# Cross-attention memory path: transposed copy taken from the host, split without PSUM banks, and row statistics computed once for both layers

A Trainium2 kernel in raw Bass, reviewed for correctness before it was run.

## The reference

~~~python
import math
import jax
import jax.numpy as jnp
from jax import lax
import numpy as np
D_MODEL = 2048
BATCH = 1
SEQ = 256
DEPTH = 2
CHUNK = 64
Q_BLOCK = 128
N_MEM = 256
MAX_OFFSET = 4096
H_A = 4
DK_A = 64
DV_A = 2 * DK_A
H_B = 6
D_B = 128
FORGET_BIAS_CENTRE = 2.0
H_C = 6
Q_LORA = 512
KV_LORA = 256
D_NOPE = 64
D_ROPE = 32
DV_C = 128
ROPE_THETA = 10000.0
D_MIX = H_A * DV_A + H_B * D_B + H_C * DV_C
SPLIT_SIZES = (H_A * 2 * DK_A, H_A * 2 * DK_A, H_A * DV_A,
               H_B * D_B, H_B * D_B, H_B * D_B, H_B,
               Q_LORA, KV_LORA, D_ROPE)
D_IN = 2 * H_A * 2 * DK_A + H_A * DV_A + 3 * H_B * D_B + H_B + Q_LORA + KV_LORA + D_ROPE
N_BUCKETS = 32
MAX_DISTANCE = 512
H_X = 4
D_X = 128
D_FF = 4096
CONV_W = 3
EPS = 1e-6
NEG_INF = -1e30
kernel_name = "hymba_style_diff_fox_mla_streaming_trunk"
def _split_points():
    pts, acc = [], 0
    for s in SPLIT_SIZES[:-1]:
        acc += s
        pts.append(acc)
    return pts
def rms(x):
    xf = x.astype(jnp.float32)
    return (xf * lax.rsqrt(jnp.mean(xf * xf, axis=-1, keepdims=True) + EPS)).astype(x.dtype)
def rmsnorm(x, g):
    return rms(x) * g.astype(x.dtype)
def rope_angles(positions, dtype):
    inv = ROPE_THETA ** (-jnp.arange(0, D_ROPE, 2, dtype=jnp.float32) / D_ROPE)
    ang = positions.astype(jnp.float32)[..., None] * inv
    return jnp.cos(ang).astype(dtype), jnp.sin(ang).astype(dtype)
def apply_rope(t, cos, sin):
    t1, t2 = t[..., :D_ROPE // 2], t[..., D_ROPE // 2:]
    return jnp.concatenate([t1 * cos - t2 * sin, t2 * cos + t1 * sin], axis=-1)
def t5_bucket(rel):
    half = N_BUCKETS // 2
    max_exact = half // 2
    ret = jnp.where(rel > 0, half, 0)
    n = jnp.abs(rel)
    nf = jnp.maximum(n, 1).astype(jnp.float32)
    large = max_exact + (jnp.log(nf / max_exact) / math.log(MAX_DISTANCE / max_exact)
                         * (half - max_exact)).astype(jnp.int32)
    large = jnp.minimum(large, half - 1)
    return ret + jnp.where(n < max_exact, n, large)
def to_blocks(t):
    b, s = t.shape[0], t.shape[1]
    t = t.reshape((b, s // Q_BLOCK, Q_BLOCK) + t.shape[2:])
    return jnp.moveaxis(t, 1, 0)
def from_blocks(t):
    t = jnp.moveaxis(t, 0, 1)
    return t.reshape((t.shape[0], t.shape[1] * t.shape[2]) + t.shape[3:])
def hybrid_mixer(h, positions, rel_bias, w_in, b_forget, lam, lam_init,
                 q_norm, kv_norm, w_uq, w_ukv, head_norm, w_out):
    B, S, _ = h.shape
    f32 = jnp.float32
    qa, ka, va, qb, kb, vb, fb, cq, ckv, kr = jnp.split(h @ w_in, _split_points(), axis=-1)
    qa = qa.reshape(B, S, H_A, 2, DK_A)
    ka = ka.reshape(B, S, H_A, 2, DK_A)
    va = va.reshape(B, S, H_A, DV_A)
    lam = lam.astype(f32)
    lam_val = jnp.exp(jnp.sum(lam[0] * lam[1])) - jnp.exp(jnp.sum(lam[2] * lam[3])) + lam_init
    qb = qb.reshape(B, S, H_B, D_B)
    kb = kb.reshape(B, S, H_B, D_B)
    vb = vb.reshape(B, S, H_B, D_B)
    log_f = jax.nn.log_sigmoid(fb.astype(f32) + b_forget.astype(f32))
    cum_f = jnp.cumsum(log_f, axis=1)
    cum_f_k = jnp.transpose(cum_f, (0, 2, 1))
    cq = rmsnorm(cq, q_norm)
    ckv = rmsnorm(ckv, kv_norm)
    qc = (cq @ w_uq).reshape(B, S, H_C, D_NOPE + D_ROPE)
    kvc = (ckv @ w_ukv).reshape(B, S, H_C, D_NOPE + DV_C)
    qn, qr = qc[..., :D_NOPE], qc[..., D_NOPE:]
    kn, vc = kvc[..., :D_NOPE], kvc[..., D_NOPE:]
    cos, sin = rope_angles(positions, h.dtype)
    qr = apply_rope(qr, cos[:, :, None], sin[:, :, None])
    kr = apply_rope(kr, cos, sin)
    k_idx = jnp.arange(S)
    def attend_block(args):
        blk, qa_b, qb_b, fq_b, qn_b, qr_b, pq_b = args
        q_idx = blk * Q_BLOCK + jnp.arange(Q_BLOCK)
        chunk_ok = (k_idx[None, :] // CHUNK) <= (q_idx[:, None] // CHUNK)
        frame_ok = k_idx[None, :] <= q_idx[:, None]
        bucket = t5_bucket(positions[:, None, :] - pq_b[:, :, None])
        bias = jnp.moveaxis(rel_bias[bucket], -1, 1)[:, :, None].astype(f32)
        s_a = jnp.einsum('bqhmd,bkhmd->bhmqk', qa_b, ka).astype(f32) * DK_A ** -0.5 + bias
        p_a = jax.nn.softmax(jnp.where(chunk_ok, s_a, NEG_INF), axis=-1)
        p_a = p_a[:, :, 0] - lam_val * p_a[:, :, 1]
        o_a = jnp.einsum('bhqk,bkhd->bqhd', p_a.astype(va.dtype), va)
        s_b = (jnp.einsum('bqhd,bkhd->bhqk', qb_b, kb).astype(f32) * D_B ** -0.5
               + jnp.transpose(fq_b, (0, 2, 1))[..., None] - cum_f_k[:, :, None, :])
        p_b = jax.nn.softmax(jnp.where(frame_ok, s_b, NEG_INF), axis=-1)
        o_b = jnp.einsum('bhqk,bkhd->bqhd', p_b.astype(vb.dtype), vb)
        s_c = (jnp.einsum('bqhd,bkhd->bhqk', qn_b, kn)
               + jnp.einsum('bqhr,bkr->bhqk', qr_b, kr)).astype(f32) * (D_NOPE + D_ROPE) ** -0.5
        p_c = jax.nn.softmax(jnp.where(chunk_ok, s_c, NEG_INF), axis=-1)
        o_c = jnp.einsum('bhqk,bkhd->bqhd', p_c.astype(vc.dtype), vc)
        return o_a, o_b, o_c
    n_blk = S // Q_BLOCK
    o_a, o_b, o_c = lax.map(attend_block, (jnp.arange(n_blk), to_blocks(qa), to_blocks(qb),
                                           to_blocks(cum_f), to_blocks(qn), to_blocks(qr),
                                           to_blocks(positions)))
    o_a = rms(from_blocks(o_a)) * (1.0 - lam_init)
    o_b = rms(from_blocks(o_b))
    o_c = rms(from_blocks(o_c))
    o = jnp.concatenate([o_a.reshape(B, S, -1), o_b.reshape(B, S, -1), o_c.reshape(B, S, -1)],
                        axis=-1) * head_norm.astype(h.dtype)
    return o @ w_out
def memory_xattn(h, mem_n, wq, wkv, wo):
    B, S, _ = h.shape
    q = (h @ wq).reshape(B, S, H_X, D_X)
    k, v = jnp.split(mem_n @ wkv, 2, axis=-1)
    k = k.reshape(B, N_MEM, H_X, D_X)
    v = v.reshape(B, N_MEM, H_X, D_X)
    s = jnp.einsum('bqhd,bkhd->bhqk', q, k).astype(jnp.float32) * D_X ** -0.5
    p = jax.nn.softmax(s, axis=-1)
    o = jnp.einsum('bhqk,bkhd->bqhd', p.astype(v.dtype), v).reshape(B, S, H_X * D_X)
    return o @ wo
def conv_ffn(h, w_up, conv_w, conv_b, w_down):
    S = h.shape[1]
    u = h @ w_up
    up = jnp.pad(u, ((0, 0), (CONV_W - 1, 0), (0, 0)))
    c = conv_b.astype(h.dtype)
    for tap in range(CONV_W):
        c = c + up[:, tap:tap + S] * conv_w[tap]
    gate, val = jnp.split(c, 2, axis=-1)
    return (jax.nn.gelu(gate, approximate=True) * val) @ w_down
def setup_inputs(seed: int = 0) -> dict:
    key = jax.random.key(seed)
    ks = jax.random.split(key, 22)
    f32 = jnp.float32
    def nrm(k, shape, scale):
        return jax.random.normal(k, shape, f32) * scale
    def gain(k, shape):
        return 1.0 + 0.05 * jax.random.normal(k, shape, f32)
    x = nrm(ks[0], (BATCH, SEQ, D_MODEL), 1.0)
    mem = nrm(ks[1], (BATCH, N_MEM, D_MODEL), 1.0)
    offset = jax.random.randint(ks[2], (BATCH, 1), 0, MAX_OFFSET, dtype=jnp.int32)
    positions = offset + jnp.arange(SEQ, dtype=jnp.int32)[None, :]
    rel_bias = nrm(ks[3], (N_BUCKETS, H_A), 0.5)
    w_in = nrm(ks[4], (DEPTH, D_MODEL, D_IN), D_MODEL ** -0.5)
    b_forget = FORGET_BIAS_CENTRE + 0.5 * jax.random.normal(ks[5], (DEPTH, H_B), f32)
    lam = nrm(ks[6], (DEPTH, 4, DK_A), 0.1)
    q_norm = gain(ks[7], (DEPTH, Q_LORA))
    kv_norm = gain(ks[8], (DEPTH, KV_LORA))
    w_uq = nrm(ks[9], (DEPTH, Q_LORA, H_C * (D_NOPE + D_ROPE)), Q_LORA ** -0.5)
    w_ukv = nrm(ks[10], (DEPTH, KV_LORA, H_C * (D_NOPE + DV_C)), KV_LORA ** -0.5)
    head_norm = gain(ks[11], (DEPTH, D_MIX))
    w_out = nrm(ks[12], (DEPTH, D_MIX, D_MODEL), D_MIX ** -0.5)
    norm_gains = gain(ks[13], (DEPTH, 6, D_MODEL))
    mem_norm = gain(ks[14], (DEPTH, D_MODEL))
    wq_x = nrm(ks[15], (DEPTH, D_MODEL, H_X * D_X), D_MODEL ** -0.5)
    wkv_x = nrm(ks[16], (DEPTH, D_MODEL, 2 * H_X * D_X), D_MODEL ** -0.5)
    wo_x = nrm(ks[17], (DEPTH, H_X * D_X, D_MODEL), (H_X * D_X) ** -0.5)
    w_up = nrm(ks[18], (DEPTH, D_MODEL, 2 * D_FF), D_MODEL ** -0.5)
    conv_w = nrm(ks[19], (DEPTH, CONV_W, 2 * D_FF), CONV_W ** -0.5)
    conv_b = nrm(ks[20], (DEPTH, 2 * D_FF), 0.02)
    w_down = nrm(ks[21], (DEPTH, D_FF, D_MODEL), D_FF ** -0.5)
    return {"x": x, "mem": mem, "positions": positions, "rel_bias": rel_bias,
            "w_in": w_in, "b_forget": b_forget, "lam": lam, "q_norm": q_norm,
            "kv_norm": kv_norm, "w_uq": w_uq, "w_ukv": w_ukv, "head_norm": head_norm,
            "w_out": w_out, "norm_gains": norm_gains, "mem_norm": mem_norm,
            "wq_x": wq_x, "wkv_x": wkv_x, "wo_x": wo_x, "w_up": w_up,
            "conv_w": conv_w, "conv_b": conv_b, "w_down": w_down}
def reference(x, mem, positions, rel_bias, w_in, b_forget, lam, q_norm, kv_norm, w_uq, w_ukv,
              head_norm, w_out, norm_gains, mem_norm, wq_x, wkv_x, wo_x, w_up, conv_w, conv_b,
              w_down):
    for i in range(DEPTH):
        g = norm_gains[i]
        lam_init = 0.8 - 0.6 * math.exp(-0.3 * i)
        h = rmsnorm(x, g[0])
        y = hybrid_mixer(h, positions, rel_bias, w_in[i], b_forget[i], lam[i], lam_init,
                         q_norm[i], kv_norm[i], w_uq[i], w_ukv[i], head_norm[i], w_out[i])
        x = x + rmsnorm(y, g[1])
        mem_n = rmsnorm(mem, mem_norm[i])
        h = rmsnorm(x, g[2])
        x = x + rmsnorm(memory_xattn(h, mem_n, wq_x[i], wkv_x[i], wo_x[i]), g[3])
        h = rmsnorm(x, g[4])
        x = x + rmsnorm(conv_ffn(h, w_up[i], conv_w[i], conv_b[i], w_down[i]), g[5])
    return x
_drawn_inputs = setup_inputs
def setup_inputs(seed=0):
    import zlib
    import numpy as np
    out = dict(_drawn_inputs(seed))
    spreads = {}
    factors = {'conv_b': 2.82}
    for name, (base, spread) in spreads.items():
        noise = np.random.default_rng([zlib.crc32(name.encode()), seed]).standard_normal(out[name].shape)
        drawn = base * np.exp(spread * noise) if base else spread * noise
        out[name] = jnp.asarray(drawn.astype(out[name].dtype))
    for name, factor in factors.items():
        out[name] = (out[name] * factor).astype(out[name].dtype)
    return out
~~~

## The kernel before

This version passed the check below.

Parts that the change does not touch are left out, as marked.

~~~python
from contextlib import ExitStack
import numpy as np
import concourse.bass as bass
from concourse import mybir
F32 = mybir.dt.float32
F32R = mybir.dt.float32r
BF16 = mybir.dt.bfloat16
I32 = mybir.dt.int32
ALU = mybir.AluOpType
ACT = mybir.ActivationFunctionType
AX = mybir.AxisListType.X
P = 128
D, SEQ, DEPTH = 2048, 256, 2
TB = SEQ // P
KC = D // P
H_A, DK_A, H_B, D_B, H_C = 4, 64, 6, 128, 6
Q_LORA, KV_LORA, D_NOPE, D_ROPE = 512, 256, 64, 32
D_FF, H_X, D_X, CHUNK = 4096, 4, 128, 64
DQ_C = D_NOPE + D_ROPE
EPS, NEG = 1e-6, -1e30
HEADS = H_A + H_B + H_C
HR = D_ROPE // 2
C_QA, C_KA, C_VA, C_QB, C_KB, C_VB = 0, 512, 1024, 1536, 2304, 3072
C_F, C_CQ, C_CKV = 3840, 3846, 4358
PW = 1024
RAW = 8
SPL = 4
W_IN_GROUPS = [
# ... lines 29 to 37 left out
N_IN = sum(g[2] for g in W_IN_GROUPS)
P_OUT = N_IN
P_MEMK = P_OUT + 32
P_WQ = P_MEMK + 8
P_MEMV = P_WQ + 8
P_WO = P_MEMV + 8
P_UP = P_WO + 8
UPG = 16
P_DOWN = P_UP + 8 * UPG
NPIECES = P_DOWN + 64
assert NPIECES % RAW == 0 and all(p % RAW == 0 for p in (P_OUT, P_MEMK, P_WQ, P_MEMV, P_WO, P_UP, P_DOWN))
G_OUT = len(W_IN_GROUPS)
G_MEMK, G_WQ, G_MEMV, G_WO, G_DOWN, NGROUPS = G_OUT + 4, G_OUT + 6, G_OUT + 8, G_OUT + 9, G_OUT + 13, G_OUT + 17
HEAD_ORDER = [10, 11, 12, 13, 14, 15, 4, 5, 6, 7, 8, 9, 0, 1, 2, 3]
OUT_HEAD = 6
OUT_ORDER = ([(0, j) for j in range(OUT_HEAD)] + [(1, j) for j in range(OUT_HEAD)]
# ... lines 54 to 56 left out
NCOL = CCONV + 16 * UPG
RBF, RINIT = 0, H_B
NROW = RINIT + 2
NEAR = [1, 2, 3, 4, 5, 6, 7, 8, 14, 23, 39, 64, 108, 182, 305]
EDGES = [-t + 1 for t in NEAR] + NEAR
EDGE_ROWS = 32
NEVER = -3.0e38
C_INV, C_EDGE, C_PLUS, C_MINUS, C_SEL, C_H1 = 0, D_ROPE // 2, D_ROPE // 2 + 1, D_ROPE // 2 + 5, D_ROPE // 2 + 9, D_ROPE // 2 + 25
C_FSGN = C_H1 + DEPTH * KC
C_FSUB, C_FLO, C_FA, C_FONE, C_FNEG, C_FPOS = [C_FSGN + 1 + i for i in range(5)] + [C_FSGN + 6 + H_B]
NCONST = C_FPOS + H_B
BIAS_ROUNDS = [(0, i, 4, P) for i in range(2)] + [(1, i, 2, SEQ) for i in range(4)]
RSQRT_BITS = float(0x5f3759df)
SQ_DB = float(np.float32(np.sqrt(D_B)))
HEAD_SEQ = [("C", h) for h in range(H_C)] + [("B", h) for h in range(H_B)] + [("A", h) for h in range(H_A)]
def jobs_of(n):
    return [(n, m) for m in range(2 if HEAD_SEQ[n][0] == "A" else 1)]
JOB = {}
# ... lines 75 to 77 left out
BATCHES = {H_A + H_B: (HEADS, H_C - 1), H_A: (H_A + H_B, H_C + H_B - 1), 0: (H_A, HEADS - 1)}
LAYER_TURN = [
# ... lines 80 to 92 left out
def layer_steps(layer):
# ... lines 94 to 147 left out
    for i in range(3):
        at(63 + i, ("head_T", i))
    at(80, ("onorm", 4))
    for i in range(3, 6):
        at(79 + i, ("head_T", i))
    at(o_at[-1], ("osq", HEADS - 1), ("load_gain", 0), ("onorm", 0))
    at(98, ("head_T", 6), ("head_T", 7))
    at(99, ("load_mem",))
    at(P_OUT + 13, ("evac", G_OUT))
    at(P_OUT + 15, ("evac", G_OUT + 1))
    for i in range(8):
        at(P_OUT + 18 + i, ("mem_T", i))
    at(P_OUT + 16, ("mem_stats", 0))
    at(P_OUT + 18, ("mem_stats", 1))
    at(P_OUT + 20, ("mem_rstd",))
    at(P_OUT + 22, ("R", "mem"))
    at(P_OUT + 23, ("evac", G_OUT + 2))
    at(P_OUT + 31, ("evac", G_OUT + 3), ("y_rstd", 0))
    at(P_MEMK + 3, ("evac", G_MEMK))
    at(P_MEMK + 7, ("evac", G_MEMK + 1))
    for i in range(8):
        at(P_MEMK + i // 2, ("upd", 0, i))
        at(P_MEMK + 3 + i // 2, ("h2", i))
    at(P_MEMK + 2, ("load_gain", 1), ("x_stats", 1, 0))
    at(P_MEMK + 4, ("x_stats", 1, 1))
    at(P_MEMK + 6, ("x_rstd", 1))
    at(P_WQ + 1, ("R", "h2"))
# ... lines 175 to 211 left out
LAST_BY_TILE = 16 - SPL
H1_BEFORE = 2
LAYER_STEPS = [layer_steps(layer) for layer in range(DEPTH)]
STEPS = LAYER_STEPS[-1]
def piece_group(p):
    for gi, (_, _, n, _, _) in enumerate(W_IN_GROUPS):
        if p < n:
            return gi, p
        p -= n
def piece_width(p):
    if p >= N_IN:
        return PW
    gi, j = piece_group(p)
    _, kind, _, ch, w = W_IN_GROUPS[gi]
    return ch * w
BANKED = ("latent_T", "latent_qk_T", "head_T", "O", "T", "forget_scan", "R", "mem_T", "h1", "h1_0", "h1_1", "h2", "h3", "XS", "XT", "XO", "bias")
def bank_items():
    items = [(-1, ("h1", i)) for i in range(H1_BEFORE)]
    for layer in range(DEPTH):
        for s in LAYER_STEPS[layer]:
            if s[0] in BANKED:
                items.append((layer, s))
            elif s[0] == "S":
                items += [(layer, ("S", j)) for j in jobs_of(s[1])]
    return items
ITEM = {key: w for w, key in enumerate(bank_items())}
LAST_ITEMS = {(layer, b): max((w, key) for key, w in ITEM.items() if key[0] == layer and w % 4 == b)[1]
              for layer in range(DEPTH) for b in range(4)}
GROUP = {g[0]: i for i, g in enumerate(W_IN_GROUPS)}
GROUP_END = {}
# ... lines 242 to 244 left out
    GROUP_END[_i] = _p
for _i in range(4):
    GROUP_END[G_OUT + _i] = P_OUT + OUT_ORDER.index((_i, 7)) + 1
    GROUP_END[G_WO + _i] = P_WO + 2 * (_i + 1)
    GROUP_END[G_DOWN + _i] = P_DOWN + 16 * (_i + 1)
for _i in range(2):
    GROUP_END[G_MEMK + _i] = P_MEMK + 4 * (_i + 1)
    GROUP_END[G_WQ + _i] = P_WQ + 4 * (_i + 1)
GROUP_END[G_MEMV] = P_MEMV + 8
T_GROUPS = [i for i, g in enumerate(W_IN_GROUPS) if g[1] == "T"] + [G_MEMK, G_MEMK + 1, G_WQ, G_WQ + 1]
T_BEFORE = dict(zip(T_GROUPS, [None] + T_GROUPS))
LATENT_CHUNKS = [[0, 1], [2], [3], [4], [5]]
TSPLITTED = ("latent_T", "head_T", "mem_T", "h1", "h1_0", "h1_1", "h2", "h3", "XO")
TSPLIT = {key: n for n, key in enumerate(k for k in ITEM if k[1][0] in TSPLITTED)}
class Steps:
    def __init__(self, eng, sem):
        self.eng, self.sem, self.n = eng, sem, 0
    def done(self, ins):
        ins.then_inc(self.sem, 1)
        self.n += 1
        self.eng.wait_ge(self.sem, self.n)
def build(nc, stream, x_in, mem_in, pos_in, consts_in, cols_in, rows_in, lam_in, gains_in, out):
    with ExitStack() as ctx:
        def sem(name):
            return ctx.enter_context(nc.semaphore(name))
        base = (nc.sbuf_base + 31) // 32 * 32
        K = 1024
        def sb(name, shape, off, dt=F32):
            n = int(np.prod(shape[1:])) * (2 if dt == BF16 else 4)
            assert base + off + n <= nc.sbuf_usable_end, (name, off, n)
            return nc.alloc_sbuf_tensor_at(name, shape, dt, offset=base + off)
        raw = sb("raw", [P, RAW, PW], 0)
        w_hi = sb("w_hi", [P, SPL, PW], 32 * K, F32R)
        w_lo = sb("w_lo", [P, SPL, PW], 48 * K, F32R)
# ... lines 279 to 281 left out
        BIG = 112 * K
# ... lines 283 to 305 left out
        pos_i = sb("pos_i", [P, SEQ + TB + 2 * 32], BIG + 21 * K, I32)
        pos = sb("pos", [P, SEQ + TB + 2 * 32], BIG + 22 * K + 512)
        posk, posg = pos[:, 0:SEQ], pos[:, SEQ + TB:].rearrange("p (t s r) -> p t s r", t=TB, r=8)
        past_edge = sb("past_edge", [P, SEQ], BIG + 24 * K)
        dtab = sb("dtab", [P, 3, H_A], BIG + 25 * K)
        dpart = sb("dpart", [P, 3, H_A], BIG + 25 * K + 64, BF16)
        tab_bd = sb("tab_bd", [P, 3, EDGE_ROWS], BIG + 25 * K + 128, BF16)
        ind = sb("ind", [P, 2, 2048], BIG, BF16)
        bias_raw0 = sb("bias_raw0", [P, 2, 512], BIG + 60 * K)
        bias_raw1 = sb("bias_raw1", [P, 4, 512], BIG + 28 * K)
        h2_t = sb("h2_t", [P, KC, 2, SEQ], BIG, F32R)
        y_a = sb("y_a", [P, 8, TB, 256], BIG + 32 * K)
        m_nat = sb("m_nat", [P, TB, D], BIG + 48 * K)
        kx_t = sb("kx_t", [P, H_X, SEQ], BIG + 48 * K)
        qx_t = sb("qx_t", [P, H_X, SEQ], BIG + 52 * K)
        vx = sb("vx", [P, TB, 512], BIG + 56 * K)
        px_t = sb("px_t", [P, H_X, 2, SEQ], BIG + 32 * K)
        px = sb("px", [P, H_X, TB, SEQ], BIG + 40 * K)
        xo_t = sb("xo_t", [P, 4, 2, SEQ], BIG, F32R)
        act_t = sb("act_t", [P, 2 * KC, 2, SEQ], BIG, F32R)
        gain_f = sb("gain_f", [P, D], 176 * K)
        y_f = sb("y_f", [P, 8, TB, 256], 96 * K)
        SCR = 176 * K
        s_sb = sb("s_sb", [P, 3, 384], SCR)
        p_t = sb("p_t", [P, 384], SCR + 4 * K + 512)
# ... lines 331 to 384 left out
        ps = ctx.enter_context(nc.psum_tensor("ps", [P, 8, 512], F32))
# ... lines 386 to 401 left out
        vx_first = sem("vx_first")
        lat_sq = sem("lat_sq")
        rstx_ready = sem("rstx_ready")
        rstm_ready = sem("rstm_ready")
        y_sq = sem("y_sq")
        y_half = sem("y_half")
        down_first = sem("down_first")
        x_tile0 = sem("x_tile0")
        out_ready = sem("out_ready")
        gain_here = sem("gain_here")
        par_here = sem("par_here")
        mem_here = sem("mem_here")
        first_here = sem("first_here")
        pos_here = sem("pos_here")
        x_first = sem("x_first")
        piece_first = sem("piece_first")
        first_hi = sem("first_hi")
        first_lo = sem("first_lo")
        setup_pool = sem("setup_pool")
        setup_dve = sem("setup_dve")
        setup_act = sem("setup_act")
        tab_ready = sem("tab_ready")
        rst_ready = sem("rst_ready")
        up_sum = sem("up_sum")
        up_tap = sem("up_tap")
# ... lines 427 to 471 left out
        def x_block(l, k, i):
            return x_ready, l * 24 + (8 + 8 * k + i + 1)
        def pieces_used(l, p):
            return split_free, l * NPIECES + (SPL + p)
        def score_tile_slot(n):
# ... lines 477 to 479 left out
        def bank(l, item):
            return ps[:, 4 + ITEM[(l, item)] % 4, :]
        def tsplit_job(item, layer):
            kind, i = item
            two = [2 * i, 2 * i + 1]
# ... lines 485 to 499 left out
        bias_hbm0 = nc.dram_tensor("bias_hbm0", (4 * H_A, 4, 8 * P), F32, kind="Internal").ap()
        bias_hbm1 = nc.dram_tensor("bias_hbm1", (4 * H_A, 4, 8 * SEQ), F32, kind="Internal").ap()
# ... lines 502 to 535 left out
        def _(pe):
# ... lines 537 to 548 left out
            for l in range(DEPTH):
# ... lines 550 to 557 left out
                def nat_mm(g, slot, c0, src, chunks, width, first, last, col=0, woff=0, tbs=range(TB)):
# ... lines 559 to 569 left out
                    return mm
                def t_mm(g, slot, src, chunks, first, last):
                    hi = w_hi[:, slot, :].rearrange("p (c n) -> p c n", n=256)
                    lo = w_lo[:, slot, :].rearrange("p (c n) -> p c n", n=256)
# ... lines 574 to 581 left out
                    return mm
                def tile_ready(item):
                    pe.wait_ge(*item_read(l, item))
                def w_in_piece(p):
# ... lines 586 to 599 left out
                    else:
                        if gi == 0:
                            pe.wait_ge(*item_read(-1 if l == 0 and j < H1_BEFORE else l, ("h1", j)))
                        if p == 0:
                            pe.wait_ge(first_lo, 1)
# ... lines 605 to 610 left out
                def up_piece(half, j, p, last_bank=None):
# ... lines 612 to 614 left out
                    for cc in range(2):
                        c = 2 * j + cc
                        for n0 in ((2, 0) if last_bank in (0, 1) else (0, 2)):
                            pair = (n0 + 1, n0) if last_bank == n0 else (n0, n0 + 1)
                            for nt in pair:
                                if nt == last_bank and cc == 0:
                                    pe.wait_ge(*item_read(l, ("R", "h3")))
                                pe.matmul(ps[:, 4 * half + nt, :], hi[:, cc, nt * P:(nt + 1) * P], h_t[:, c, :, :],
                                          start=(c == 0), stop=False, skip_group_check=True)
# ... lines 624 to 627 left out
                def piece(p):
# ... lines 629 to 632 left out
                        if j == 0:
                            take_acc(G_OUT + k)
                        take_piece(p)
                        tile_ready(("head_T", j))
                        nat_mm(G_OUT + k, p % SPL, 0, o_t, HEAD_ORDER[2 * j:2 * j + 2], 512, j == 0, j == 7).then_inc(split_free, 1)
                    elif p < P_MEMV:
                        k, j = (p - P_MEMK) // 4, (p - P_MEMK) % 4
                        src, tiles = (m_t, "mem_T") if k < 2 else (h2_t, "h2")
                        if j == 0:
                            take_acc(G_MEMK + k)
                        take_piece(p)
                        for t in range(2):
                            tile_ready((tiles, 2 * j + t))
                        t_mm(G_MEMK + k, p % SPL, src, range(4 * j, 4 * j + 4), j == 0, j == 3).then_inc(split_free, 1)
                    elif p < P_WO:
                        j = p - P_MEMV
                        if j == 0:
                            take_acc(G_MEMV)
                        take_piece(p)
                        if j < 7:
                            nat_mm(G_MEMV, p % SPL, 0, m_t, [2 * j, 2 * j + 1], 512, j == 0, False).then_inc(split_free, 1)
                        else:
                            nat_mm(G_MEMV, p % SPL, 0, m_t, [2 * j, 2 * j + 1], 512, False, True, tbs=(0,)).then_inc(memv_first, 1)
                            nat_mm(G_MEMV, p % SPL, 0, m_t, [2 * j, 2 * j + 1], 512, False, True, tbs=(1,)).then_inc(split_free, 1)
                    elif p < P_UP:
# ... lines 658 to 678 left out
                def x_tile(step):
# ... lines 680 to 684 left out
                    else:
                        pe.wait_ge(*x_block(l, {"h2": 0, "h3": 1}[kind], i))
                    x_transposes(take_bank(step), i)
                for step in LAYER_STEPS[l]:
# ... lines 689 to 695 left out
                    elif kind in ("h1_0", "h1_1"):
# ... lines 697 to 702 left out
                        for kk in range(2):
                            mm = pe.transpose(b[:, kk * P:(kk + 1) * P], x[:, tb, (2 * i + kk) * P:(2 * i + kk + 1) * P], ident[:])
                        mm.then_inc(bank_done, 1)
                    elif kind == "cq_tile":
                        j, tb = step[1:]
                        if j == 0 and tb == 0:
                            take_acc(0)
                        take_piece(j)
                        tile_ready((f"h1_{tb}", j))
                        mm = nat_mm(0, j % SPL, 0, h_t, [2 * j, 2 * j + 1], 512, j == 0, False, tbs=(tb,))
                        if tb == 1:
                            mm.then_inc(split_free, 1)
                    elif kind == "mem_T":
                        i = step[1]
                        pe.wait_ge(mem_here, l * 16 + 16)
                        b = take_bank(step)
                        for kk in range(2):
                            for tb in range(TB):
                                mm = pe.transpose(b[:, kk * SEQ + tb * P:kk * SEQ + (tb + 1) * P],
                                                  m_nat[:, tb, (2 * i + kk) * P:(2 * i + kk + 1) * P], ident[:])
                        mm.then_inc(bank_done, 1)
                    elif kind == "bias":
                        i = step[1]
                        pe.wait_ge(ind_ready, i + 1)
                        pe.wait_ge(tab_ready, 1)
                        b = take_bank(step)
                        for part in range(3):
                            for s in range(4):
                                mm = pe.matmul(b[32 * s:32 * s + 32, :], tab_bd[:, part, :], ind[:, i % 2, 512 * s:512 * s + 512],
                                               start=(part == 0), stop=(part == 2), skip_group_check=True)
                        mm.then_inc(bank_done, 1)
                    elif kind == "R":
                        if step[1] == "mem":
                            pe.wait_ge(rstm_ready, l + 1)
                        else:
                            pe.wait_ge(rstx_ready, l * 3 + int(step[1][1]))
                        src = rst_m if step[1] == "mem" else rst_x
                        b = take_bank(step)
                        for tb in range(TB):
                            mm = pe.matmul(b[:, tb * P:(tb + 1) * P], src[:, tb:tb + 1].to_broadcast([P, P]), ident[:],
                                           start=True, stop=True)
                        mm.then_inc(bank_done, 1)
                    elif kind == "XS":
                        h = step[1]
                        pe.wait_ge(*acc_read(l, G_MEMK + h // 2))
                        pe.wait_ge(*acc_read(l, G_WQ + h // 2))
                        b = take_bank(step)
                        for tb in range(TB):
                            mm = pe.matmul(b[:, tb * SEQ:(tb + 1) * SEQ], qx_t[:, h, tb * P:(tb + 1) * P], kx_t[:, h, :],
                                           start=True, stop=True)
                        mm.then_inc(bank_done, 1)
                    elif kind == "XT":
                        h = step[1]
                        pe.wait_ge(xpn_ready, l * H_X + h + 1)
                        b = take_bank(step)
                        for kb in range(2):
                            for tb in range(TB):
                                mm = pe.transpose(b[:, kb * SEQ + tb * P:kb * SEQ + (tb + 1) * P],
                                                  px[:, h, tb, kb * P:(kb + 1) * P], ident[:])
                        mm.then_inc(bank_done, 1)
                    elif kind == "XO":
                        if step[1] > 0:
                            continue
                        pe.wait_ge(vx_first, l + 1)
                        for h in range(H_X):
                            pe.wait_ge(*item_read(l, ("XT", h)))
                            b = take_bank(("XO", h))
                            pe.matmul(b[:, 0:SEQ], vx[:, 0, h * P:(h + 1) * P], px_t[:, h, 0, :],
                                      start=True, stop=False, skip_group_check=True)
                        pe.wait_ge(*acc_read(l, G_MEMV))
                        for h in range(H_X):
                            b = bank(l, ("XO", h))
                            pe.matmul(b[:, 0:SEQ], vx[:, 1, h * P:(h + 1) * P], px_t[:, h, 1, :],
                                      start=False, stop=True, skip_group_check=True).then_inc(bank_done, 1)
                    elif kind == "latent_T":
                        pe.wait_ge(c_scaled, l + 1)
                        b = take_bank(step)
                        for kk, c in enumerate(LATENT_CHUNKS[step[1]]):
                            src = cq[:, :, c * P:(c + 1) * P] if c < 4 else ckv[:, :, (c - 4) * P:(c - 3) * P]
                            for tb in range(TB):
                                mm = pe.transpose(b[:, kk * SEQ + tb * P:kk * SEQ + (tb + 1) * P], src[:, tb, :], ident[:])
                        mm.then_inc(bank_done, 1)
                    elif kind == "latent_qk_T":
                        h = step[1]
                        pe.wait_ge(k_cat_ready, l + 1)
                        b = take_bank(step)
                        for a, src in enumerate((q_nat, k_cat)):
                            for tb in range(TB):
                                mm = pe.transpose(b[0:DQ_C, a * SEQ + tb * P:a * SEQ + (tb + 1) * P], src[:, tb, h, :], ident[:])
                        mm.then_inc(bank_done, 1)
                    elif kind == "forget_scan":
                        pe.wait_ge(lf_ready, l + 1)
                        b = take_bank(step)
                        for tb in range(TB):
                            mm = pe.transpose(b[:, tb * P:(tb + 1) * P], z_w[:, tb].rearrange("p g h -> p (g h)"), ident[:])
                        mm.then_inc(bank_done, 1)
                    elif kind == "S":
                        hk, h = HEAD_SEQ[step[1]]
# ... lines 801 to 807 left out
                        else:
                            pe.wait_ge(*item_read(l, ("latent_qk_T", h)))
                        for job in jobs_of(step[1]):
                            b = take_bank(("S", job))
# ... lines 812 to 887 left out
        def _(act):
# ... lines 889 to 907 left out
            act.activation(w_hi[:, 0, 0:512], raw[:, 0, 0:512], ACT.Copy).then_inc(first_hi, 1)
            act.wait_ge(bank_done, 1)
            hi_tile(*tsplit_job(("h1", 0), 0), ps[:, 4, :])
            act.wait_ge(landed[0], 16)
            act.activation(w_hi[:, 0, 512:1024], raw[:, 0, 512:1024], ACT.Copy).then_inc(hi_ready, 1)
            act.wait_ge(bank_done, 2)
            hi_tile(*tsplit_job(("h1", 1), 0), ps[:, 5, :])
            split_hi(1, 1, 16, 2, piece_width(1))
            for l in range(DEPTH):
# ... lines 917 to 934 left out
                def group_done(g, dyn=0):
                    act.wait_ge(*pieces_used(l, dyn + GROUP_END[g]))
                def x_stats(k, half):
                    act.wait_ge(x_ready, l * 24 + (4 + 4 * half + 8 * k))
# ... lines 939 to 944 left out
                def t_evac_lo(g):
                    group_done(g)
                    if T_BEFORE[g] is not None:
                        act.wait_ge(*acc_read(l, T_BEFORE[g]))
                    act.activation(t_lo[:], ps[:, 2 * acc_slot(l, g):2 * acc_slot(l, g) + 2, SEQ:2 * SEQ], ACT.Copy).then_inc(t_lo_ready, 1)
                def y_squares(g, yk):
                    group_done(g)
                    if yk > 0:
                        act.wait_ge(y_sq, l * 24 + 2 * yk)
                    for tb in range(TB):
                        if tb == 1:
                            act.wait_ge(y_half, l * 11 + yk + 1)
                        act.activation(junk[:, 512 * tb:512 * tb + 512], acc(l, g, tb), ACT.Square,
                                       accum_out=ysq[:, tb, yk % 4:yk % 4 + 1]).then_inc(y_sq, 1)
                def y_square(layer, tb):
                    if tb == 0:
                        act.wait_ge(down_first, layer + 1)
                    else:
                        act.wait_ge(*pieces_used(layer, NPIECES))
                    act.wait_ge(y_sq, layer * 24 + 22)
                    act.activation(junk[:, 512 * tb:512 * tb + 512], acc(layer, G_DOWN + 3, tb), ACT.Square,
                                   accum_out=ysq[:, tb, 3:4]).then_inc(y_sq, 1)
                def load_params():
                    act.wait_ge(x_ready, l * 24 + 8)
                    act.dma_start(cols[:], cols_in[l]).then_inc(par_here, 16)
                    act.dma_start(rows[:], rows_in[l].partition_broadcast(P)).then_inc(par_here, 16)
                    act.dma_start(lam_row[:], lam_in[l].partition_broadcast(P)).then_inc(par_here, 16)
                for step in LAYER_STEPS[l]:
                    kind = step[0]
# ... lines 974 to 976 left out
                        y_square(l - 1, step[1])
                    elif kind == "params":
                        load_params()
                    elif kind == "evac":
                        gi = step[1]
                        if G_OUT <= gi < G_MEMK:
                            y_squares(gi, gi - G_OUT)
                            continue
                        if G_WO <= gi < G_DOWN:
                            y_squares(gi, 4 + gi - G_WO)
                            continue
                        if gi == G_MEMV:
                            act.wait_ge(rstm_ready, l + 1)
                            act.wait_ge(memv_first, l + 1)
                            act.activation(vx[:, 0, :], acc(l, gi, 0), ACT.Copy, scale=rst_m[:, 0:1]).then_inc(vx_first, 1)
                            group_done(gi)
                            act.activation(vx[:, 1, :], acc(l, gi, 1), ACT.Copy, scale=rst_m[:, 1:2]).then_inc(acc_free[acc_slot(l, gi)], 1)
                            continue
                        if gi >= G_MEMK:
                            t_evac_lo(gi)
                            continue
                        name = W_IN_GROUPS[gi][0]
                        if W_IN_GROUPS[gi][1] == "T":
                            t_evac_lo(gi)
                            continue
# ... lines 1002 to 1031 left out
                    elif kind == "bias":
                        i = step[1]
                        b = read_bank(step)
                        dst = bias_raw0[:, i, :] if i < 2 else bias_raw1[:, i - 2, :]
                        act.activation(dst, b, ACT.Copy).then_inc(bias_out, 1)
                        act.wait_ge(bias_out, i + 1)
                        act.sem_inc(bank_free[ITEM[(l, step)] % 4], 1)
# ... lines 1039 to 1075 left out
                        for tb in range(TB):
                            ins = act.activation(junk_o[:, tb, :], o_nat[:, tb, col * P:(col + 1) * P], ACT.Square,
                                                 accum_out=o_sq[:, tb, col:col + 1])
                        ins.then_inc(osq_ready, 1)
                    elif kind == "load_gain":
                        if step[1] == 0:
                            act.wait_ge(*item_done(l, ("O", HEADS - 1)))
                        else:
                            act.wait_ge(*acc_read(l, G_OUT + 3))
                        act.dma_start(gain_a[:], gains_in[l * 3 + step[1]].partition_broadcast(P)).then_inc(gain_here, 16)
                    elif kind == "load_mem":
                        act.wait_ge(*item_done(l, ("head_T", 7)))
                        act.dma_start(m_nat[:], mem_in.rearrange("(t p) d -> p t d", p=P)).then_inc(mem_here, 16)
                    elif kind == "mem_stats":
                        tb = step[1]
                        act.wait_ge(mem_here, l * 16 + 16)
                        act.wait_ge(y_sq, l * 24 + 4)
                        if tb == 1:
                            act.wait_ge(mem_sq, l * 2 + 1)
                        act.activation(junk[:], m_nat[:, tb, :], ACT.Square, accum_out=ssq[:, tb:tb + 1]).then_inc(mem_sq, 1)
                    elif kind == "XS":
                        h = step[1]
                        act.wait_ge(xm_ready, l * H_X + h + 1)
                        b = bank(l, step)
                        for tb in range(TB):
                            ins = act.activation(px[:, h, tb, :], b[:, tb * SEQ:(tb + 1) * SEQ], ACT.Exp,
                                                 bias=nmax[:, h, tb:tb + 1], scale=float(D_X ** -0.5),
                                                 accum_out=sums[:, h, tb:tb + 1])
                        free_bank(ins, step)
                    elif kind == "XT":
                        b = read_bank(step)
# ... lines 1107 to 1114 left out
                    elif step == ("forget", "exp"):
                        act.wait_ge(f_abs, l + 1)
                        act.activation(e_f[:], e_f[:], ACT.Exp, scale=-1.0).then_inc(f_exp, 1)
                    elif step == ("forget", "ln"):
                        act.wait_ge(f_one, l + 1)
# ... lines 1120 to 1136 left out
                def up_tail(i, half, j):
                    g = i * 2 + half
                    if j == 0:
                        act.wait_ge(*pieces_used(l, i * 16 + (P_UP + 8 * half + 8)))
                        act.wait_ge(up_free[1 - half], l * (UPG // 2) + i + (1 + half))
                        act.activation(up_lo[:], ps[:, 4 * half:4 * half + 4, SEQ:2 * SEQ], ACT.Copy).then_inc(up_lo_ready, 1)
                    if j == 3:
                        act.wait_ge(up_conv_ready, l * UPG + g + 1)
                        act.activation(up_g[:], up_c[:, 0:2, :], ACT.Gelu_apprx_tanh).then_inc(up_gelu_ready, 1)
                    if j == 5:
                        act.wait_ge(up_mul_ready, l * UPG + g + 2)
                        act.activation(act_t[:, bass.ds(2 * g, 2), 0, :], up_a[:], ACT.Copy).then_inc(up_hi_ready, 1)
                with act.Fori(0, UPG // 2 - 1) as i:
                    for j in range(8):
# ... lines 1151 to 1161 left out
                act.wait_ge(act_ready, l * UPG + UPG)
                act.dma_start(gain_f[:], gains_in[l * 3 + 2].partition_broadcast(P)).then_inc(gain_here, 16)
                for j in range(8, 16):
                    split(P_DOWN + SPL + j)
# ... lines 1166 to 1174 left out
        def _(dve):
# ... lines 1176 to 1266 left out
            for l in range(DEPTH):
# ... lines 1268 to 1334 left out
                for step in LAYER_STEPS[l]:
# ... lines 1336 to 1350 left out
                    elif kind == "evac":
                        gi = step[1]
                        if gi >= G_OUT:
                            if gi < G_MEMK:
                                y_gain(gi, gi - G_OUT, y_a, gain_a)
                            elif gi < G_WQ:
                                if gi == G_MEMK:
                                    dve.wait_ge(*item_read(l, ("R", "mem")))
                                k = gi - G_MEMK
                                t_evac(gi, kx_t[:, 2 * k:2 * k + 2, :], rm_t)
                            elif gi < G_MEMV:
                                if gi == G_WQ:
                                    dve.wait_ge(*item_read(l, ("R", "h2")))
                                k = gi - G_WQ
                                t_evac(gi, qx_t[:, 2 * k:2 * k + 2, :], r_t)
# ... lines 1366 to 1369 left out
                        if W_IN_GROUPS[gi][1] == "T":
                            if name == "qb0":
                                dve.wait_ge(*item_read(l, ("R", "h1")))
                            t, i = {"qa": qa_t, "ka": ka_t, "qb": qb_t, "kb": kb_t}[name[:2]], int(name[2])
                            t_evac(gi, t[:, 2 * i:2 * i + 2, :], r_t)
                    elif kind == "ind":
                        i = step[1]
                        tb, blk, rows_of, keys = BIAS_ROUNDS[i]
                        if i >= 2:
                            dve.wait_ge(*item_done(l, ("bias", i - 2)))
                        if i == 0:
                            dve.wait_ge(edge_ready, 1)
# ... lines 1382 to 1402 left out
                        dve.tensor_tensor(ra, k2, trig[:, 1], ALU.mult)
                        dve.tensor_tensor(kr[:, :, HR:], k2, trig[:, 0], ALU.mult)
                        st.done(dve.tensor_tensor(rb, k1, trig[:, 1], ALU.mult))
                        dve.tensor_tensor(kr[:, :, 0:HR], kr[:, :, 0:HR], ra, ALU.subtract)
                        st.done(dve.tensor_tensor(kr[:, :, HR:], kr[:, :, HR:], rb, ALU.add))
                    elif kind in TSPLITTED:
                        tsplit(step)
                    elif kind == "x_rstd":
                        dve.wait_ge(x_sq, l * 6 + 2 * step[1] + 2)
                        st.done(dve.tensor_reduce(xsum[:], xsq[:], AX, ALU.add))
                        rsqrt(rst_x[:], 8, 8 + TB, [(xsum[:], D, TB)])
                        dve.sem_inc(rstx_ready, 1)
                    elif kind == "mem_rstd":
                        dve.wait_ge(mem_sq, l * 2 + 2)
                        rsqrt(rst_m[:], 8, 8 + TB, [(ssq[:, 0:TB], D, TB)])
                        dve.sem_inc(rstm_ready, 1)
                    elif kind == "y_rstd":
                        y_rstd()
                    elif kind == "upd":
                        x_update(y_f if step[1] == 2 else y_a, step[2])
                    elif kind == "lam":
                        dve.wait_ge(*item_read(l, ("h1", 7)))
                        dve.wait_ge(par_here, l * 48 + 48)
                        lp = lam_prod.rearrange("p a h d -> p (a h d)")[:, 0:128].rearrange("p (m d) -> p m d", m=2)
                        lrow = lam_row[:].rearrange("p (m a d) -> p m a d", m=2, a=2)
                        st.done(dve.tensor_tensor(lp, lrow[:, :, 0, :], lrow[:, :, 1, :], ALU.mult))
# ... lines 1429 to 1437 left out
                    elif kind == "XN":
                        h = step[1]
                        dve.wait_ge(*item_read(l, ("XS", h)))
                        st.done(dve.reciprocal(rcp[:, h, :], sums[:, h, :]))
                        for tb in range(TB):
# ... lines 1443 to 1714 left out
def kernel(**inputs):
# ... lines 1716 to 1757 left out
    consts[:, C_FSUB] = np.where(group % 2 == 0, 1, -1)
    consts[:, C_FLO] = group % 2
    consts[:, C_FA], consts[:, C_FONE] = group < 2, group >= 2
    for h in range(H_B):
        consts[:, C_FNEG + h] = (np.arange(P) % 32 == h) & (group >= 2)
        consts[:, C_FPOS + h] = (np.arange(P) % 32 == h) & (group < 2)
    positions = w["positions"].reshape(SEQ)
    pos_lay = np.zeros((P, SEQ + TB + 2 * 32), np.int32)
    pos_lay[:, 0:SEQ] = positions
    pos_lay[:, SEQ:SEQ + TB] = positions.reshape(TB, P).T
    pos_lay[:, SEQ + TB:] = np.repeat(positions.reshape(TB, 4, 32).transpose(1, 0, 2).reshape(4, 64), 32, axis=0)
    arrays = {"stream": _stream(w), "x_in": w["x"].reshape(SEQ, D), "mem_in": w["mem"].reshape(SEQ, D),
              "pos_in": pos_lay, "consts_in": consts, "cols_in": cols,
              "rows_in": rows, "lam_in": w["lam"].reshape(DEPTH, -1), "gains_in": gains}
    arrays = {k: np.ascontiguousarray(a) for k, a in arrays.items()}
    nc = bacc.Bacc("TRN2", target_bir_lowering=False, num_devices=1)
    args = [nc.dram_tensor(n, a.shape, mybir.dt.from_np(a.dtype), kind="ExternalInput").ap() for n, a in arrays.items()]
    out = nc.dram_tensor("out", (SEQ, D), F32, kind="ExternalOutput").ap()
    build(nc, *args, out)
    r = run_bass_kernel_spmd(nc, [arrays], core_ids=[0])
    return r.results[0]["out"].reshape(1, SEQ, D)
~~~

## The change

The change removes the TensorE transposes of the cross-attention memory. The host supplies `mem_t_in` already laid out as [partition, chunk, token], and ScalarE and VectorE split it straight from SBUF into the hi and lo halves of `m_t`. Two new semaphores, `mem_hi` and `mem_tile`, replace the bank handshakes. Because `mem` is the same in both layers, its row statistics and `rst_m` are computed only in layer 0, from a row-major copy parked at 80K once the first mixer input is dead.

~~~diff
--- before.py
+++ after.py
@@ -156,11 +156,13 @@
     at(P_OUT + 13, ("evac", G_OUT))
     at(P_OUT + 15, ("evac", G_OUT + 1))
     for i in range(8):
         at(P_OUT + 18 + i, ("mem_T", i))
-    at(P_OUT + 16, ("mem_stats", 0))
-    at(P_OUT + 18, ("mem_stats", 1))
-    at(P_OUT + 20, ("mem_rstd",))
+    if layer == 0:
+        at(P_OUT + 2, ("load_mem_rows",))
+        at(P_OUT + 16, ("mem_stats", 0))
+        at(P_OUT + 17, ("mem_stats", 1))
+        at(P_OUT + 20, ("mem_rstd",))
     at(P_OUT + 22, ("R", "mem"))
     at(P_OUT + 23, ("evac", G_OUT + 2))
     at(P_OUT + 31, ("evac", G_OUT + 3), ("y_rstd", 0))
     at(P_MEMK + 3, ("evac", G_MEMK))
@@ -223,9 +225,9 @@
         return PW
     gi, j = piece_group(p)
     _, kind, _, ch, w = W_IN_GROUPS[gi]
     return ch * w
-BANKED = ("latent_T", "latent_qk_T", "head_T", "O", "T", "forget_scan", "R", "mem_T", "h1", "h1_0", "h1_1", "h2", "h3", "XS", "XT", "XO", "bias")
+BANKED = ("latent_T", "latent_qk_T", "head_T", "O", "T", "forget_scan", "R", "h1", "h1_0", "h1_1", "h2", "h3", "XS", "XT", "XO", "bias")
 def bank_items():
     items = [(-1, ("h1", i)) for i in range(H1_BEFORE)]
     for layer in range(DEPTH):
         for s in LAYER_STEPS[layer]:
@@ -253,18 +255,18 @@
 GROUP_END[G_MEMV] = P_MEMV + 8
 T_GROUPS = [i for i, g in enumerate(W_IN_GROUPS) if g[1] == "T"] + [G_MEMK, G_MEMK + 1, G_WQ, G_WQ + 1]
 T_BEFORE = dict(zip(T_GROUPS, [None] + T_GROUPS))
 LATENT_CHUNKS = [[0, 1], [2], [3], [4], [5]]
-TSPLITTED = ("latent_T", "head_T", "mem_T", "h1", "h1_0", "h1_1", "h2", "h3", "XO")
+TSPLITTED = ("latent_T", "head_T", "h1", "h1_0", "h1_1", "h2", "h3", "XO")
 TSPLIT = {key: n for n, key in enumerate(k for k in ITEM if k[1][0] in TSPLITTED)}
 class Steps:
     def __init__(self, eng, sem):
         self.eng, self.sem, self.n = eng, sem, 0
     def done(self, ins):
         ins.then_inc(self.sem, 1)
         self.n += 1
         self.eng.wait_ge(self.sem, self.n)
-def build(nc, stream, x_in, mem_in, pos_in, consts_in, cols_in, rows_in, lam_in, gains_in, out):
+def build(nc, stream, x_in, mem_in, mem_t_in, pos_in, consts_in, cols_in, rows_in, lam_in, gains_in, out):
     with ExitStack() as ctx:
         def sem(name):
             return ctx.enter_context(nc.semaphore(name))
         base = (nc.sbuf_base + 31) // 32 * 32
@@ -314,9 +316,10 @@
         bias_raw0 = sb("bias_raw0", [P, 2, 512], BIG + 60 * K)
         bias_raw1 = sb("bias_raw1", [P, 4, 512], BIG + 28 * K)
         h2_t = sb("h2_t", [P, KC, 2, SEQ], BIG, F32R)
         y_a = sb("y_a", [P, 8, TB, 256], BIG + 32 * K)
-        m_nat = sb("m_nat", [P, TB, D], BIG + 48 * K)
+        m_nat = sb("m_nat", [P, TB, D], 80 * K)
+        m_x = sb("m_x", [P, KC, SEQ], BIG + 48 * K)
         kx_t = sb("kx_t", [P, H_X, SEQ], BIG + 48 * K)
         qx_t = sb("qx_t", [P, H_X, SEQ], BIG + 52 * K)
         vx = sb("vx", [P, TB, 512], BIG + 56 * K)
         px_t = sb("px_t", [P, H_X, 2, SEQ], BIG + 32 * K)
@@ -410,8 +413,11 @@
         out_ready = sem("out_ready")
         gain_here = sem("gain_here")
         par_here = sem("par_here")
         mem_here = sem("mem_here")
+        mem_x_here = sem("mem_x_here")
+        mem_hi = sem("mem_hi")
+        mem_tile = sem("mem_tile")
         first_here = sem("first_here")
         pos_here = sem("pos_here")
         x_first = sem("x_first")
         piece_first = sem("piece_first")
@@ -641,9 +647,12 @@
                         if j == 0:
                             take_acc(G_MEMK + k)
                         take_piece(p)
                         for t in range(2):
-                            tile_ready((tiles, 2 * j + t))
+                            if tiles == "mem_T":
+                                pe.wait_ge(mem_tile, l * 8 + (2 * j + t + 1))
+                            else:
+                                tile_ready((tiles, 2 * j + t))
                         t_mm(G_MEMK + k, p % SPL, src, range(4 * j, 4 * j + 4), j == 0, j == 3).then_inc(split_free, 1)
                     elif p < P_WO:
                         j = p - P_MEMV
                         if j == 0:
@@ -711,17 +720,8 @@
                         tile_ready((f"h1_{tb}", j))
                         mm = nat_mm(0, j % SPL, 0, h_t, [2 * j, 2 * j + 1], 512, j == 0, False, tbs=(tb,))
                         if tb == 1:
                             mm.then_inc(split_free, 1)
-                    elif kind == "mem_T":
-                        i = step[1]
-                        pe.wait_ge(mem_here, l * 16 + 16)
-                        b = take_bank(step)
-                        for kk in range(2):
-                            for tb in range(TB):
-                                mm = pe.transpose(b[:, kk * SEQ + tb * P:kk * SEQ + (tb + 1) * P],
-                                                  m_nat[:, tb, (2 * i + kk) * P:(2 * i + kk + 1) * P], ident[:])
-                        mm.then_inc(bank_done, 1)
                     elif kind == "bias":
                         i = step[1]
                         pe.wait_ge(ind_ready, i + 1)
                         pe.wait_ge(tab_ready, 1)
@@ -732,9 +732,9 @@
                                                start=(part == 0), stop=(part == 2), skip_group_check=True)
                         mm.then_inc(bank_done, 1)
                     elif kind == "R":
                         if step[1] == "mem":
-                            pe.wait_ge(rstm_ready, l + 1)
+                            pe.wait_ge(rstm_ready, 1)
                         else:
                             pe.wait_ge(rstx_ready, l * 3 + int(step[1][1]))
                         src = rst_m if step[1] == "mem" else rst_x
                         b = take_bank(step)
@@ -985,9 +985,9 @@
                         if G_WO <= gi < G_DOWN:
                             y_squares(gi, 4 + gi - G_WO)
                             continue
                         if gi == G_MEMV:
-                            act.wait_ge(rstm_ready, l + 1)
+                            act.wait_ge(rstm_ready, 1)
                             act.wait_ge(memv_first, l + 1)
                             act.activation(vx[:, 0, :], acc(l, gi, 0), ACT.Copy, scale=rst_m[:, 0:1]).then_inc(vx_first, 1)
                             group_done(gi)
                             act.activation(vx[:, 1, :], acc(l, gi, 1), ACT.Copy, scale=rst_m[:, 1:2]).then_inc(acc_free[acc_slot(l, gi)], 1)
@@ -1084,15 +1084,26 @@
                             act.wait_ge(*acc_read(l, G_OUT + 3))
                         act.dma_start(gain_a[:], gains_in[l * 3 + step[1]].partition_broadcast(P)).then_inc(gain_here, 16)
                     elif kind == "load_mem":
                         act.wait_ge(*item_done(l, ("head_T", 7)))
+                        act.dma_start(m_x[:], mem_t_in).then_inc(mem_x_here, 16)
+                    elif kind == "load_mem_rows":
+                        act.wait_ge(*pieces_used(l, P_OUT))
                         act.dma_start(m_nat[:], mem_in.rearrange("(t p) d -> p t d", p=P)).then_inc(mem_here, 16)
+                    elif kind == "mem_T":
+                        i = step[1]
+                        act.wait_ge(*pieces_used(l, P_OUT))
+                        act.wait_ge(mem_x_here, l * 16 + 16)
+                        dst, chunks, gains = tsplit_job(step, l)
+                        for kk, c in enumerate(chunks):
+                            ins = act.activation(dst[:, c, 0, :], m_x[:, c, :], ACT.Copy, scale=gains[kk])
+                        ins.then_inc(mem_hi, 1)
                     elif kind == "mem_stats":
                         tb = step[1]
-                        act.wait_ge(mem_here, l * 16 + 16)
+                        act.wait_ge(mem_here, 16)
                         act.wait_ge(y_sq, l * 24 + 4)
                         if tb == 1:
-                            act.wait_ge(mem_sq, l * 2 + 1)
+                            act.wait_ge(mem_sq, 1)
                         act.activation(junk[:], m_nat[:, tb, :], ACT.Square, accum_out=ssq[:, tb:tb + 1]).then_inc(mem_sq, 1)
                     elif kind == "XS":
                         h = step[1]
                         act.wait_ge(xm_ready, l * H_X + h + 1)
@@ -1411,10 +1422,14 @@
                         dve.wait_ge(x_sq, l * 6 + 2 * step[1] + 2)
                         st.done(dve.tensor_reduce(xsum[:], xsq[:], AX, ALU.add))
                         rsqrt(rst_x[:], 8, 8 + TB, [(xsum[:], D, TB)])
                         dve.sem_inc(rstx_ready, 1)
+                    elif kind == "mem_T":
+                        dve.wait_ge(mem_hi, l * 8 + step[1] + 1)
+                        c = 2 * step[1]
+                        lo_tile(*tsplit_job(step, l), m_x[:, c:c + 2, :].rearrange("p c s -> p (c s)")).then_inc(mem_tile, 1)
                     elif kind == "mem_rstd":
-                        dve.wait_ge(mem_sq, l * 2 + 2)
+                        dve.wait_ge(mem_sq, 2)
                         rsqrt(rst_m[:], 8, 8 + TB, [(ssq[:, 0:TB], D, TB)])
                         dve.sem_inc(rstm_ready, 1)
                     elif kind == "y_rstd":
                         y_rstd()
@@ -1766,8 +1781,9 @@
     pos_lay[:, 0:SEQ] = positions
     pos_lay[:, SEQ:SEQ + TB] = positions.reshape(TB, P).T
     pos_lay[:, SEQ + TB:] = np.repeat(positions.reshape(TB, 4, 32).transpose(1, 0, 2).reshape(4, 64), 32, axis=0)
     arrays = {"stream": _stream(w), "x_in": w["x"].reshape(SEQ, D), "mem_in": w["mem"].reshape(SEQ, D),
+              "mem_t_in": w["mem"].reshape(SEQ, KC, P).transpose(2, 1, 0),
               "pos_in": pos_lay, "consts_in": consts, "cols_in": cols,
               "rows_in": rows, "lam_in": w["lam"].reshape(DEPTH, -1), "gains_in": gains}
     arrays = {k: np.ascontiguousarray(a) for k, a in arrays.items()}
     nc = bacc.Bacc("TRN2", target_bir_lowering=False, num_devices=1)
~~~

## The check

The check is the build for the chip, then a run in the instruction-level simulator with its race detector on. The run must end, and the outputs must be finite and agree with the reference within bounds. The ways it can end:

A. it passes
B. a data race: two accesses to the same memory (SBUF, PSUM or DRAM) that nothing orders, a PSUM bank conflict among them
C. a semaphore race: a wait that different increments can meet, or an increment or clear that is not ordered with a wait and can change what the wait sees
D. deadlock or hang: instructions wait on each other for ever, whether the build finds the cycle, the simulator stops, or the run times out
E. NaN or inf turns up in an output or on the way
F. wrong values: finite, but they differ from the reference by more than the check allows
G. a read of memory that was never written or still holds another tile's data, or an access out of bounds
H. the build refuses the kernel: no space, an operand or instruction that the hardware rules do not allow, or a check of the builder such as low-precision accumulation
I. the chip stops the program with an error

## The review, before the run

Several allocations and helpers are left out. Their placement is inferred from the visible offsets.

**`m_nat` at 80K (16 KiB), the riskiest move.**
- Weights end at 64K, `y_f` sits at 96K and `BIG` starts at 112K. That fits `x` at 64K–80K and `h_t`/`m_t` sharing 80K–112K. The new `pieces_used(l, P_OUT)` wait before writing `m_t` fits too.
- The row load issues after the same wait, so every w_in matmul that reads h1 has finished.
- Attention output cannot live here, because it is produced while h1 is still being read. The head_T 7 wait on the `BIG + 48 * K` load suggests it lies there.

**`m_nat` against `m_t`.**
- At 2 KiB per chunk, `m_nat` covers chunks 0–7, which are tiles 0–3.
- ScalarE runs stats at P_OUT+16 and +17, then mem_T 0 at +18. The second stat was moved from +18, where it would have followed tile 0.
- Stats 1 waits `mem_sq` ≥ 1, so tiles 0 and 1 overwrite rows already fully read.
- Tiles 2 and 3 overwrite what stats 1 reads, with only ScalarE program order between them. This is a write after a read on one in-order engine, not a RAW or WAW. This place deserves the least trust.
- VectorE's lo writes follow `mem_hi`, which ScalarE raises after both stats.

**`m_x` at BIG+48K.**
- It takes the range and the head_T 7 wait of the old `m_nat`. 16×256×4 bytes is the same 16 KiB.
- Its readers are ScalarE, after `mem_x_here` ≥ 16 or 32, and VectorE, after `mem_hi`.
- `kx_t`, `qx_t` and `vx` overwrite it only after memory-group matmuls. Those matmuls waited on `mem_tile`, so all eight tile reads precede them.

**Counts.**
- `mem_hi` and `mem_tile` rise 8 per layer, and the waits are l*8+i+1. The last MEMK piece of a group (j=3, t=1) asks for l*8+8, exactly the total.
- MEMV pieces follow MEMK on TensorE, so they need no wait of their own.
- `mem_sq` reaches 2, `mem_here` 16 and `rstm_ready` 1, all in layer 0. Every visible wait was lowered to match. A leftover per-layer wait in hidden code would hang layer 1.

**Deadlock.**
- The ScalarE wait at P_OUT+2 concerns pieces split well before that step.
- VectorE reaches `mem_rstd` after mem_T 0–2, whose ScalarE halves depend only on the load and on old pieces.
- TensorE's R("mem") comes at +22.

**PSUM banks.**
- Eight items per layer disappear, and 8 mod 4 = 0, so every later item keeps its bank. `LAST_ITEMS` and the `last_bank` order in `up_piece` therefore keep theirs.
- Only R("mem") moves, from five places later to directly after head_T 7, and it goes through `take_bank`.
- `TSPLIT` is rebuilt without the mem_T keys. VectorE tests `TSPLITTED` first, and mem_T is no longer in it.

**junk.** Stats still wait `y_sq` ≥ 4. y_squares 2 at +23 waits for pieces whose splits follow stats 1 on ScalarE.

**Layout.**
- `reshape(SEQ, KC, P).transpose(2, 1, 0)` gives [p, c, s] = mem[s, 128c+p], as the transposes did.
- The lo source flattens two chunks into 512 columns, matching the old bank layout.
- The argument order of `build` matches `arrays`.

**Numerics.**
- The rms of `mem` does not depend on the layer, and the gain still comes per layer from `tsplit_job(step, l)`.
- `rst_m` must now survive into layer 1. Only `mem_rstd` visibly writes it, but its address is not shown.
- The arithmetic is otherwise unchanged: a Copy with a gain, then the residue.

**Builder.** `lo_tile` must return its last instruction. The three added semaphores should fit within the 256 on the core, of which some are reserved.

Chances: A 0.81, B 0.07, C 0.01, D 0.03, E 0.01, F 0.04, G 0.01, H 0.02, I 0.00.

Forecast: A

## The result

The version failed with a data race.

~~~text
RaceCondition: Single-core race (core 0)
WRITE(m_t_54) without proper synchronization with prior op READ(m_nat_89) which is Activation instruction #323, but this WRITE is only synchronized with Activation instructions through #321.
Prior Instruction I-10138 : ACT Activation wait:S[mem_sq]>=1 out=[dt.bfloat16@junk_106_set:[[2048, 128], [1, 2048]], dt.float32@ssq_126_set+1:[[32, 128], [1, 1]]] in=[dt.float32@m_nat_89_set+2048:[[4096, 128], [1, 2048]], 0, 1, 0] func=ActivationFunctionType.Square  update:S[mem_sq]++1
Current Instruction I-10158 : ACT Activation wait:S[mem_x_here]>=16 out=[dt.float32r@m_t_54_set+2048:[[8192, 128], [1, 256]]] in=[dt.float32@m_x_90_set+1024:[[4096, 128], [1, 256]], 0, dt.float32@cols_119_set+36:[[326, 128], [1, 1]], 0] func=ActivationFunctionType.Copy 
~~~

## The repair

A later version passed the same check. Against the failing version:

~~~diff
--- before.py
+++ after.py
@@ -1086,18 +1086,19 @@
                     elif kind == "load_mem":
                         act.wait_ge(*item_done(l, ("head_T", 7)))
                         act.dma_start(m_x[:], mem_t_in).then_inc(mem_x_here, 16)
                     elif kind == "load_mem_rows":
                         act.wait_ge(*pieces_used(l, P_OUT))
                         act.dma_start(m_nat[:], mem_in.rearrange("(t p) d -> p t d", p=P)).then_inc(mem_here, 16)
                     elif kind == "mem_T":
                         i = step[1]
                         act.wait_ge(*pieces_used(l, P_OUT))
+                        act.wait_ge(mem_sq, 2)
                         act.wait_ge(mem_x_here, l * 16 + 16)
                         dst, chunks, gains = tsplit_job(step, l)
                         for kk, c in enumerate(chunks):
                             ins = act.activation(dst[:, c, 0, :], m_x[:, c, :], ACT.Copy, scale=gains[kk])
                         ins.then_inc(mem_hi, 1)
                     elif kind == "mem_stats":
                         tb = step[1]
                         act.wait_ge(mem_here, 16)
                         act.wait_ge(y_sq, l * 24 + 4)
~~~

## Why

The change moves the row-major memory copy onto the buffer that the split writes:

`m_nat = sb("m_nat", [P, TB, D], 80 * K)`

The declaration of `m_t` is left out, but the message shows that the two overlap, and its offsets fit an `m_t` that starts at 80K.

- The prior read is `m_nat_89_set+2048`, 2048 fp32 elements per partition. That is row block `tb = 1`, 8 KiB to 16 KiB into `m_nat`, or 88K to 96K.
- The current write is `m_t_54_set+2048`. An `m_t` row holds 8192 elements over 16 chunks, so a chunk takes 512 elements, and 2048/512 is chunk 4.
- The source `m_x_90_set+1024`, at 256 elements per chunk, is also chunk 4. The instruction is therefore the first copy of `("mem_T", 2)`. Its wait of 16 on `mem_x_here` makes it layer 0.
- With `m_t` starting at 80K, chunk 4 begins at 88K, the first byte that `("mem_stats", 1)` reads.

On ScalarE, `("mem_stats", 1)` comes at P_OUT+17 and `("mem_T", 2)` at P_OUT+20. Before its copies, `mem_T` waits only on:

`act.wait_ge(*pieces_used(l, P_OUT))`
`act.wait_ge(mem_x_here, l * 16 + 16)`

The first concerns matmuls of older pieces. The second concerns a DMA issued at the `load_mem` step, before the statistics. Neither follows the completion of `mem_stats` 1. That instruction raises `mem_sq` from 1 to 2, and ScalarE does not wait for 2 before the write. Only program order stands between read and write, and the detector does not accept it. The read is Activation instruction #323, and the write is synchronized with Activation instructions only through #321.

Tiles 0 and 1 fill chunks 0 to 3, 80K to 88K, which is row block 0. `mem_stats` 1 had itself waited `act.wait_ge(mem_sq, 1)`, so the end of `mem_stats` 0 was observed. This fits chunk 4 being the first address reported. The version before had `m_nat` at `BIG + 48 * K`, away from `m_t`, so the hazard arises with the move.

The repair is a single added line in the ScalarE `mem_T` branch:

`act.wait_ge(mem_sq, 2)`

`mem_sq` counts only the two statistics, so 2 means that both have completed. Every hi copy then starts after `m_nat` is fully read. Tile 3 (chunks 6 and 7, also in row block 1) is covered as well. VectorE's lo writes follow through `mem_hi`. In layer 1 the semaphore already stands at 2 and the wait passes at once; `m_nat` is not used there. Both statistics precede `mem_T` in the ScalarE stream, so the wait adds no cycle.

The line adds a real order between read and overwrite, so it cures the missing edge and does not hide it. The later version passed. The diff contains nothing else.

Not settled: which instructions are #321 and #322 (`mem_stats` 0 is a likely candidate for #321), and the declared address of `m_t`, which is only inferred from the two offsets.

## On a chip

Harm on a chip is unlikely but not excluded by anything shown. The Trainium skill's ScalarE and PSUM pages describe a strict FIFO queue and an overlap of about 93 ns between back-to-back ACTIVATEs, and by the schedule at least the four copies of tiles 0 and 1 lie between the read and the write. The stale same-engine accesses that the skill measures are reads after writes, not writes after reads, and no chip run is shown.

## The review in hindsight

The review found the exact place and then gave it too little weight. It wrote: "Tiles 2 and 3 overwrite what stats 1 reads, with only ScalarE program order between them. This is a write after a read on one in-order engine, not a RAW or WAW. This place deserves the least trust." It inferred the overlap correctly, gave B 0.07 and chose A at 0.81.

The unchecked step was that the detector treats a same-engine write after a read more leniently than the other hazards. Nothing in the code shown supports that exception. The code argues against leaning on program order: `mem_stats` 1 waits on `mem_sq` before it reuses `junk` on the same engine, `y_squares` waits on `y_sq` in the same way, and `Steps.done` makes an engine wait on its own increment. The two waits before `junk` guard writes after writes, so they do not by themselves settle the case of a write after a read.

The review also had the deciding count in hand. `mem_sq` reaches 2, ScalarE has waited only for 1, and the `mem_T` branch names only `pieces_used` and `mem_x_here`. The review's own remark on tiles 2 and 3 already says that row block 1 has no semaphore edge; what it did not do was count that as a race. Its account of tiles 0 and 1 was right, and it is the same test that row block 1 fails.

## What to carry to other kernels

When a buffer is moved onto an address range that another buffer already uses, list for each byte range the last reader and the first new writer, and find the semaphore wait between them (or, where both run on one engine, a wait or an explicit drain). The race detector here does not take program order on ScalarE as synchronization for a write after a read. A wait that covers the first half of a buffer need not cover the second: compare the count waited for with the count the last reader raises.
